# A change to a kernel

A Trainium2 kernel in Tile for eight cores. Each change is traced through the code before it is run; then its result is given, and at the end why.

## The inputs

From the reference program:

~~~python
D_MODEL = 2048
BATCH = 1
SEQ = 256
DEPTH = 2
N_MIXERS = 2
N_CONF = (DEPTH + 1) // 2
N_MAMBA = DEPTH // 2
CONF_KERNEL = 31
D_FF = 4 * D_MODEL
MB_EXPAND = 2
D_INNER = MB_EXPAND * D_MODEL
MB_HEADDIM = 64
MB_HEADS = D_INNER // MB_HEADDIM
MB_GROUPS = 8
MB_HPG = MB_HEADS // MB_GROUPS
MB_STATE = 128
MB_CONV = 4
MB_CHUNK = 128
MB_CONV_CH = D_INNER + 2 * MB_GROUPS * MB_STATE
MB_IN_COLS = 2 * D_INNER + 2 * MB_GROUPS * MB_STATE + MB_HEADS
EPS = 1e-6
kernel_name = "hybrid_conformer_conv_mamba2_ssd_adaln"
_drawn_inputs = setup_float32
def setup_float32(seed: int = 0) -> dict:
    key = jax.random.key(0)
    ks = jax.random.split(key, 32)
    f32 = jnp.float32
    def nrm(k, shape, scale):
        return jax.random.normal(k, shape, f32) * scale
    dt0 = jnp.exp(jax.random.uniform(ks[20], (N_MAMBA, MB_HEADS), f32, np.log(1e-3), np.log(1e-1)))
    dt_bias = dt0 + jnp.log(-jnp.expm1(-dt0))
    a_log = jnp.log(jax.random.uniform(ks[21], (N_MAMBA, MB_HEADS), f32, 1.0, 16.0))
    return {
        "x": nrm(ks[0], (BATCH, SEQ, D_MODEL), 1.0),
        "c": nrm(ks[1], (BATCH, D_MODEL), 1.0),
        "w_mod": nrm(ks[2], (DEPTH, D_MODEL, 6 * D_MODEL), 0.5 * D_MODEL ** -0.5),
        "b_mod": nrm(ks[3], (DEPTH, 6 * D_MODEL), 0.02),
        "norm_mix_g": 1.0 + nrm(ks[4], (DEPTH, D_MODEL), 0.02),
        "norm_mlp_g": 1.0 + nrm(ks[5], (DEPTH, D_MODEL), 0.02),
        "final_norm_g": 1.0 + nrm(ks[6], (D_MODEL,), 0.02),
        "cf_w_pw1": nrm(ks[7], (N_CONF, D_MODEL, 2 * D_MODEL), D_MODEL ** -0.5),
        "cf_b_pw1": nrm(ks[8], (N_CONF, 2 * D_MODEL), 0.02),
        "cf_w_dw": nrm(ks[9], (N_CONF, CONF_KERNEL, D_MODEL), CONF_KERNEL ** -0.5),
        "cf_b_dw": nrm(ks[10], (N_CONF, D_MODEL), 0.02),
        "cf_ln_g": 1.0 + nrm(ks[11], (N_CONF, D_MODEL), 0.02),
        "cf_ln_b": nrm(ks[12], (N_CONF, D_MODEL), 0.02),
        "cf_w_pw2": nrm(ks[13], (N_CONF, D_MODEL, D_MODEL), D_MODEL ** -0.5),
        "cf_b_pw2": nrm(ks[14], (N_CONF, D_MODEL), 0.02),
        "mb_w_in": nrm(ks[15], (N_MAMBA, D_MODEL, MB_IN_COLS), D_MODEL ** -0.5),
        "mb_conv_w": nrm(ks[16], (N_MAMBA, MB_CONV, MB_CONV_CH), MB_CONV ** -0.5),
        "mb_conv_b": nrm(ks[17], (N_MAMBA, MB_CONV_CH), 0.02),
        "mb_dt_bias": dt_bias,
        "mb_a_log": a_log,
        "mb_d": 1.0 + nrm(ks[18], (N_MAMBA, MB_HEADS), 0.02),
        "mb_norm_g": 1.0 + nrm(ks[19], (N_MAMBA, D_INNER), 0.02),
        "mb_w_out": nrm(ks[22], (N_MAMBA, D_INNER, D_MODEL), D_INNER ** -0.5),
        "mlp_w1": nrm(ks[23], (DEPTH, D_MODEL, D_FF), D_MODEL ** -0.5),
        "mlp_w2": nrm(ks[24], (DEPTH, D_FF, D_MODEL), D_FF ** -0.5),
    }
def setup_float32(seed=0):
    import zlib
    import numpy as np
    out = dict(_drawn_inputs(seed))
    spreads = {}
    factors = {'norm_mix_g': 6.126,
     'norm_mlp_g': 4.384,
     'final_norm_g': 7.93,
     'cf_b_pw1': 8.0,
     'cf_b_dw': 6.936,
     'cf_ln_g': 8.0,
     'cf_ln_b': 8.0,
     'cf_b_pw2': 8.0,
     'mb_conv_b': 54.687,
     'mb_d': 64.0,
     'mb_norm_g': 64.0}
    for name, (base, spread) in spreads.items():
        noise = np.random.default_rng([zlib.crc32(name.encode()), seed]).standard_normal(out[name].shape)
        drawn = base * np.exp(spread * noise) if base else spread * noise
        out[name] = __import__('jax').numpy.asarray(drawn.astype(out[name].dtype))
    for name, factor in factors.items():
        out[name] = (out[name] * factor).astype(out[name].dtype)
    return out
def setup_inputs():
    return {k: jnp.asarray(v).astype(jnp.bfloat16) for k, v in setup_float32(0).items()}
~~~

## The kernel

This version passes the check below. Parts that the changes do not touch are left out, as marked.

~~~python
from concourse import mybir
import concourse.bass as bass
G8 = [list(range(8))]
AX = ("core_a", "core_b", "hbm")
BF = mybir.dt.bfloat16
F32 = mybir.dt.float32
I32 = mybir.dt.int32
ET = mybir.EngineType
ACT = mybir.ActivationFunctionType
ALU = mybir.AluOpType
EPS = 1e-6
NRING = 12
# ... lines 13 to 32 left out
def kernel(tc, ins, outs):
# ... lines 34 to 45 left out
    ):
        nc.allow_non_contiguous_dma(reason="small vectors").__enter__()
        def mmps(shape, dt=F32):
            return psA.tile(shape, dt, name="mm", tag="mm")
        def smps(shape, dt=F32):
            return psB.tile(shape, dt, name="sm", tag="sm")
# ... lines 52 to 61 left out
        def col_chunk(src, c0, nm):
            w = ring.tile([128, 16, 256], BF, name="w", tag="w")
            v = src.rearrange("(k p) c -> p k c", p=128)
            for q in range(4):
                wdma(w[:, 4 * q:4 * q + 4, :], v[:, 4 * q:4 * q + 4, c0])
            return w
        def row_chunk(src, kt, c0, n, nm):
            w = ring.tile([128, kt, n], BF, name="w", tag="w")
            v = src.rearrange("(k p) c -> p k c", p=128)
            step = kt // 4
            for q in range(4):
                wdma(w[:, q * step:(q + 1) * step, :], v[:, q * step:(q + 1) * step, c0:c0 + n])
            return w
        identb = cp.tile([128, 128], BF, name="identb")
        identf = cp.tile([128, 128], F32, name="identf")
        triu = cp.tile([128, 128], F32, name="triu")
        trilb = cp.tile([128, 128], BF, name="trilb")
        triub = cp.tile([128, 128], BF, name="triub")
        onesf = cp.tile([128, 128], F32, name="onesf")
# ... lines 81 to 87 left out
        VC = cp.tile([6, 768], BF, name="VC")
# ... lines 89 to 116 left out
        trilf = t1p.tile([128, 128], F32, name="trilf")
# ... lines 118 to 130 left out
        def mod_chunk(i, s):
            return col_chunk(wm[i], bass.ds(pid * 256 + s * 2048, 256), f"m{i}{s}")
# ... lines 133 to 145 left out
        w1 = [col_chunk(ins["mlp_w1"][0], slice(256 * q, 256 * q + 256), "w1") for q in range(4)]
        csg = cp.tile([16, 128], F32, name="csg")
        chl = cp.tile([16, 2, 128], BF, name="chl")
        scT = cp.tile([128, 16, 2], BF, name="scT")
# ... lines 150 to 153 left out
        pt = smps([128, 2, 16], BF)
        for j in range(2):
            nc.tensor.transpose(pt[:, j, :], chl[:, j, :], identb[0:16, 0:16])
        nc.vector.tensor_copy(scT[:], pt[:].rearrange("p j k -> p k j"))
        def columns(V, rows, n, name):
            pt_ = smps([128, n, rows + rows % 2], BF)
            for j in range(n):
                nc.tensor.transpose(pt_[:, j, 0:rows], V[:, 128 * j:128 * j + 128], identb[0:rows, 0:rows])
            cl = cp.tile([128, n, rows], F32, name=name)
# ... lines 163 to 165 left out
        diag = wp.tile([128, 62, 128], BF, name="diag", tag="diag")
        dq = [[], []]
        for a in range(2):
            for j in range(31):
                dq[j % 5 == 4].append(2 * j + a)
        def diags(n, eng):
            for _ in range(min(n, len(dq[eng]))):
                j = dq[eng].pop(0)
                sc_ = dwc[:, j % 2, j // 2:j // 2 + 1]
                if eng:
                    nc.scalar.activation(diag[:, j, :], identb[:], ACT.Copy, scale=sc_)
                else:
                    nc.vector.tensor_scalar(diag[:, j, :], identb[:], sc_, None, ALU.mult)
        mod = [cp.tile([128, 6, 2], F32, name=f"mod{i}") for i in range(2)]
        Gs = cp.tile([128, 4, 2], F32, name="Gs")
        def mod_mm(i, s, w, split=False):
            if split:
                pss = [smps([128, 2]) for _ in range(2)]
                for k in range(16):
                    for a in range(2):
                        nc.tensor.matmul(pss[a][:], lhsT=w[:, k, a * 128:a * 128 + 128], rhs=scT[:, k, :],
                                         start=(k == 0), stop=(k == 15))
                pss = [p_[:] for p_ in pss]
            else:
                ps = smps([128, 2, 2])
                for a in range(2):
                    for k in range(16):
                        nc.tensor.matmul(ps[:, a, :], lhsT=w[:, k, a * 128:a * 128 + 128], rhs=scT[:, k, :],
                                         start=(k == 0), stop=(k == 15))
                pss = [ps[:, a, :] for a in range(2)]
            for a in range(2):
                nc.vector.tensor_scalar(mod[i][:, s, a:a + 1], pss[a][:, 0:1], colsA[:, a, 6 * i + s:6 * i + s + 1], pss[a][:, 1:2],
                                        ALU.add, ALU.add)
            if s in (1, 4):
                g = colsA[:, :, 12 + i] if s == 1 else colsB[:, :, i]
                nc.vector.scalar_tensor_tensor(out=Gs[:, 2 * i + (s == 4), :], in0=mod[i][:, s, :], scalar=1.0, in1=g,
                                               op0=ALU.add, op1=ALU.mult)
        mpay = wp.tile([128, 4], F32, name="mpay")
        mall = wp.tile([128, 8, 4], F32, name="mall")
        sall = [wp.tile([128, 8, 2], F32, name=f"sall{t}") for t in range(2)]
# ... lines 206 to 209 left out
        sq_junk = wp.tile([128, 2048], BF, name="sqj", tag="la0")
        u0 = wp.tile([128, 16, 2, 128], BF, name="u0", tag="u0")
        def x_sq(t):
            ss = tp.tile([128, 2], F32, name="ss")
            for q in range(2):
                nc.scalar.activation(sq_junk[:, 0:1024], xt[:, t, 1024 * q:1024 * q + 1024], ACT.Square, accum_out=ss[:, q:q + 1])
            return ss
        def x_rs(ss):
            rs = tp.tile([128, 1], F32, name="rs")
            nc.vector.tensor_add(rs[:], ss[:, 0:1], ss[:, 1:2])
            nc.vector.tensor_scalar(rs[:], rs[:], 1.0 / 2048, EPS, ALU.mult, ALU.add)
            nc.gpsimd.tensor_tensor(rs[:], rs[:], mhalf[:], ALU.pow)
            return rs
        def x_xn(t, rs):
            xn = wp.tile([128, 2048], BF, name=f"xn{t}", tag=f"xn{t}")
            nc.vector.tensor_scalar(xn[:], xt[:, t, :], rs[:], None, ALU.mult)
            return xn
        def x_tr(t, xn):
            for q in range(2):
                px = mmps([128, 8, 128], BF)
                for j in range(8):
                    nc.tensor.transpose(px[:, j, :], xn[:, (8 * q + j) * 128:(8 * q + j + 1) * 128], identb[:])
                if q == 0:
                    nc.vector.tensor_copy(u0[:, 8 * q:8 * q + 8, t, :], px[:])
                else:
                    nc.scalar.copy(u0[:, 8 * q:8 * q + 8, t, :], px[:])
# ... lines 236 to 240 left out
        mod_mm(0, 1, w_sc, True)
# ... lines 242 to 245 left out
        mod_mm(0, 0, w_sh, True)
# ... lines 247 to 251 left out
        def u0_apply(t, lo, hi):
            for kt in range(lo, hi):
                R, a = kt // 2, kt % 2
                if kt % 3 == 2:
                    nc.scalar.activation(u0[:, kt, t], u0[:, kt, t], ACT.Identity, scale=mall[:, R, a:a + 1], bias=mall[:, R, 2 + a:3 + a])
                else:
                    nc.vector.tensor_scalar(u0[:, kt, t], u0[:, kt, t], mall[:, R, a:a + 1], mall[:, R, 2 + a:3 + a], ALU.mult, ALU.add)
# ... lines 259 to 263 left out
        la = [wp.tile([128, 8, 2, 128], BF, name=f"la{t}", tag=f"la{t}") for t in range(2)]
        c_la = [opn(f"l{t}", [la[t][:]]) for t in range(2)]
        gt_ = wp.tile([128, 2, 8, 2, 132], BF, name="gath", tag="xt")
# ... lines 267 to 269 left out
        for t in range(2):
            rt_ = wp.tile([128, 2, 8, 128], BF, name=f"recv{t}", tag=f"xn{t}")
            recvs.append([rt_[:, a] for a in range(2)])
        c_x = [opn("x0", recvs[0], 2), None]
        dtb = cp.tile([128, 8], BF, name="dtb")
        alog = cp.tile([128, 8], BF, name="alog")
        dsk = cp.tile([128, 4], BF, name="dsk")
        fg = cp.tile([128, 256], BF, name="fg")
        nc.gpsimd.memset(VC[:], 0.0)
        nc.gpsimd.dma_start(out=dtb[:], in_=ins["mb_dt_bias"][:, :].to_broadcast([128, 8]))
        nc.gpsimd.dma_start(out=alog[:], in_=ins["mb_a_log"][:, :].to_broadcast([128, 8]))
        dv = ins["mb_d"][:, :].rearrange("o (a s) -> o s a", s=2)
        for s in range(2):
            nc.gpsimd.dma_start(out=dsk[64 * s:64 * s + 64, :], in_=dv[:, s, :].to_broadcast([64, 4]))
        nc.gpsimd.dma_start(out=fg[:], in_=ins["final_norm_g"][:].unsqueeze(0).to_broadcast([128, 256]))
        cw, cb = ins["mb_conv_w"][0], ins["mb_conv_b"]
        nc.gpsimd.dma_start(out=VC[0:4, 0:512], in_=cw[:, bass.ds(pid * 512, 512)])
        nc.gpsimd.dma_start(out=VC[4:5, 0:512], in_=cb[:, bass.ds(pid * 512, 512)])
        nc.gpsimd.dma_start(out=VC[5:6, 0:512], in_=ins["mb_norm_g"][:, :])
        for j in range(2):
            nc.gpsimd.dma_start(out=VC[0:4, 512 + 128 * j:640 + 128 * j], in_=cw[:, bass.ds(pid * 128 + 4096 + 1024 * j, 128)])
# ... lines 291 to 296 stand in the diff
            w = wg if half else wa
            pvs[t][half] = mmps([128, 2, 128])
            for m in range(2):
                for k in range(16):
                    nc.tensor.matmul(pvs[t][half][:, m, :], lhsT=w[:, k, m * 128:m * 128 + 128], rhs=u0[:, k, t, :],
                                     start=(k == 0), stop=(k == 15))
                if hook and m == 0:
                    hook()
            if half == 1:
                for m in range(2):
                    sg = tp.tile([128, 128], F32, name="sg")
                    nc.scalar.activation(sg[:], pvs[t][1][:, m, :], ACT.Sigmoid, bias=colsA[:, m, 15:16])
                    nc.vector.scalar_tensor_tensor(out=vb[m][:, 30 + 128 * t:158 + 128 * t], in0=pvs[t][0][:, m, :],
                                                   scalar=colsA[:, m, 14:15], in1=sg[:], op0=ALU.add, op1=ALU.mult)
        def x_res(t):
            ph = smps([128, 2, 128], BF)
            for a in range(2):
                nc.tensor.transpose(ph[:, a, :], xl[:, t, a * 128:(a + 1) * 128], identb[:])
            nc.scalar.copy(hT[t][0][:], ph[:])
        def rowdiag(cols_, n, scale):
            dg = tp.tile([128, n, 128], F32, name=f"dg{n}")
            for j in range(n):
                nc.vector.tensor_scalar(dg[:, j, :], identf[:], cols_[:, j:j + 1], scale, ALU.mult, ALU.mult)
            return dg
        def rowmm(dg, n):
            pb = smps([128, n, 128])
            nc.tensor.matmul(pb[:], lhsT=onesf[:], rhs=dg[:], start=True, stop=True)
            return pb
        def rowbc(cols_, n, tag, scale=1.0, pool=None):
            pb = rowmm(rowdiag(cols_, n, scale), n)
            rb = (pool or tp).tile([128, n, 128], F32, name=f"rb{n}{tag}")
            nc.vector.tensor_copy(rb[:], pb[:])
            return rb
        spay = [wp.tile([128, 2], F32, name=f"spay{t}") for t in range(2)]
        lpay = [wp.tile([128, 2, 128], BF, name=f"lpay{t}") for t in range(2)]
        ys, ybs = [], []
        for t in range(2):
            ys.append(wp.tile([128, 2, 128], F32, name=f"y{t}", tag=f"y{t}"))
            ybs.append(wp.tile([128, 2, 2, 128], BF, name=f"yb{t}", tag=f"yb{t}"))
        def dwconv_mm(t, a):
            pc = mmps([128, 128])
# ... lines 338 to 341 left out
        def dwconv_post(t, a, pc):
            nc.vector.tensor_scalar(ys[t][:, a, :], pc[:], colsB[:, a, 2:3], None, ALU.add)
            nc.scalar.activation(ybs[t][:, 1, a], pc[:], ACT.Square, bias=colsB[:, a, 2:3])
# ... lines 345 to 347 left out
        def ln_stats(t):
            pst = smps([128, 2])
# ... lines 350 to 352 left out
            nc.vector.tensor_scalar(spay[t][:], pst[:], 1.0 / 2048, None, ALU.mult)
            inc = c_st[t].remote_dma_broadcast_einops(sall[t][:], spay[t][:], remote_sem=c_st[t].sems[0], repeat="R p f -> S p R f")
            c_st[t].wait_inc(c_st[t].sems[0], inc, acquire=[sall[t][:]])
        def ln_p1(t, hook=None):
            st = tp.tile([128, 2], F32, name="st")
            nc.vector.tensor_reduce(st[:], sall[t][:].rearrange("p r f -> p f r"), mybir.AxisListType.X, ALU.add)
            va = tp.tile([128, 1], F32, name="va")
            nc.vector.tensor_scalar(va[:], st[:, 0:1], st[:, 0:1], st[:, 1:2], ALU.mult, ALU.subtract)
            nc.vector.tensor_scalar(va[:], va[:], -1.0, EPS, ALU.mult, ALU.add)
            rr = tp.tile([128, 2], F32, name="rr")
# ... lines 363 to 365 left out
        def ln_p2(t, c, dg):
            rb = rowmm(dg, 2)
            yn = t1p.tile([128, 2, 128], F32, name="yn")
            nc.vector.tensor_mul(yn[:], ys[t][:], rb[:, 0:1, :].broadcast_to([128, 2, 128]))
            nc.vector.tensor_sub(yn[:], yn[:], rb[:, 1:2, :].broadcast_to([128, 2, 128]))
            for a in range(2):
                nc.scalar.activation(lpay[t][:, a, :], yn[:, a, :], ACT.Silu, scale=colsB[:, a, 3:4], bias=colsB[:, a, 4:5])
            inc = c.remote_dma_broadcast_einops(la[t][:], lpay[t][:], remote_sem=c.sems[0], repeat="R p a f -> S p R a f")
            c.wait_inc(c.sems[0], inc, acquire=[la[t][:]])
        def send_a(t, h, i, which, a):
            if a == 0:
                nc.vector.tensor_copy(pays[t][:, :, 128:129], mod[i][:, 0 if which == 0 else 3, :].unsqueeze(2))
            nc.vector.tensor_scalar(pays[t][:, a, 0:128], h[:, a, :], Gs[:, 2 * i + which, a:a + 1], None, ALU.mult)
            nc.scalar.activation(hs[t][:, a, :], h[:, a, :], ACT.Square)
        def send_b(t, c):
            pay = pays[t]
            pst = smps([128, 1])
# ... lines 383 to 388 left out
        hs = [wp.tile([128, 2, 128], BF, name=f"hs{t}") for t in range(2)]
# ... lines 390 to 393 left out
        def norm_r1(t, nm):
            st = tp.tile([128, 1], F32, name="st1")
            nc.vector.tensor_reduce(st[:], gath[t][:, :, 0, 130:132], mybir.AxisListType.XY, ALU.add)
            ms = tp.tile([128, 1], F32, name="ms")
            nc.vector.tensor_scalar(ms[:], st[:], 1.0 / 2048, EPS, ALU.mult, ALU.add)
            rc = wp.tile([128, 1], F32, name=f"rc{t}_{nm}")
            rsqrt(rc[:], ms[:])
            return rc, rowdiag(rc, 1, 1.0 / 16)
        def norm_r2(t, dg):
            pb = rowmm(dg, 1)
            rb = wp.tile([128, 1, 128], F32, name=f"rb1h{t}")
            nc.vector.tensor_copy(rb[:], pb[:])
            return rb
        pb2 = cp.tile([128, 2], F32, name="pb2")
        hb = [wp.tile([128, 2, 128], F32, name=f"hb{t}") for t in range(2)]
        def pw2(t):
            pm = [mmps([128, 128]) for m in range(2)]
            for m in range(2):
# ... lines 412 to 414 left out
                nc.vector.scalar_tensor_tensor(out=hT[t][1][:, m, :], in0=pm[m][:], scalar=mod[0][:, 2, m:m + 1], in1=hb[t][:, m, :],
                                               op0=ALU.mult, op1=ALU.add)
# ... lines 417 to 433 left out
        warm = cp.tile([1, 8], F32, name="warm")
        dgA = ln_p1(0, lambda: dwconv_post(1, 1, pcB))
        nc.scalar.activation(warm[:], onesf[0:1, 0:8], ACT.Silu)
        ln_stats(1)
        ln_p2(0, c_la[0], dgA)
        mod_mm(0, 2, w_g1)
        nc.vector.tensor_mul(pb2[:], colsB[:, :, 5], mod[0][:, 2, :])
        for t in range(2):
            for a in range(2):
                nc.vector.tensor_scalar(hb[t][:, a, :], hT[t][0][:, a, :], pb2[:, a:a + 1], None, ALU.add)
        mod_mm(0, 4, w_m4)
        dgB = ln_p1(1)
        mod_mm(0, 3, w_m3)
# ... lines 447 to 449 left out
        c_x[1] = opn("x1", recvs[1], 2)
        parts = [None, None]
        def mk_parts(t):
            pt_ = wp.tile([128, 2, 8, 128], BF, name=f"part{t}", tag=f"la{t}")
            parts[t] = [pt_[:, a] for a in range(2)]
        def evac_norm(t, ps, n, rb):
            tm = tp.tile([128, 2, 128], F32, name="tm")
            sc = tp.tile([128, 2], F32, name="shc")
            nc.vector.tensor_copy(sc[:, 0:n], ps[:, 0:n, 128])
            nc.vector.tensor_mul(tm[:, 0:n, :], ps[:, 0:n, 0:128], rb[:].broadcast_to([128, n, 128]))
# ... lines 460 to 464 left out
        hid = [wp.tile([128, 8, 128], BF, name=f"hid{t}") for t in range(2)]
        def mlp1(t, w1, nm, ev=None):
            def evac(q):
                tm, sc = evac_norm(t, pss[q], 2, rb)
                r_ = tp.tile([128, 2, 128], F32, name="rl")
                for j in range(2):
                    nc.scalar.activation(r_[:, j, :], tm[:, j, :], ACT.Relu, bias=sc[:, j:j + 1])
                nc.scalar.activation(hid[t][:, 2 * q:2 * q + 2, :], r_[:], ACT.Square)
            pss = []
            for q in range(4):
                ps = mmps([128, 2, 129])
                for j in range(2):
                    mm_k16(ps[:, j, :], w1[q], j, gath[t])
                pss.append(ps)
                if q == 0:
                    _, dg = norm_r1(t, nm)
                if q == 1:
                    rb = norm_r2(t, dg)
                    evac(0)
                if q:
                    evac(q)
                for f in (ev or {}).get(q, ()):
                    f()
        def a2a(t, a, c):
            inc = c.remote_dma_broadcast_einops(recvs[t][a], parts[t][a], remote_sem=c.sems[a], rearrange="R p S f -> S p R f")
            c.wait_inc(c.sems[a], inc, acquire=[recvs[t][a]])
        def evac_part(t, a, q, ps):
            if q == 0:
                nc.vector.tensor_copy(parts[t][a][:, 4 * q:4 * q + 4, :], ps[:])
            else:
                nc.scalar.copy(parts[t][a][:, 4 * q:4 * q + 4, :], ps[:])
        def mlp2(t, a, w2, c, hook=None):
            for q in range(2):
                ps = mmps([128, 4, 128])
                for j in range(4):
                    S = 4 * q + j
                    for k in range(8):
                        c0 = (S % 2) * 256 + a * 128
                        nc.tensor.matmul(ps[:, j, :], lhsT=w2[S // 2][:, k, c0:c0 + 128], rhs=hid[t][:, k, :],
                                         start=(k == 0), stop=(k == 7))
                evac_part(t, a, q, ps)
                if hook:
                    hook()
            a2a(t, a, c)
        def reduce_(t, a):
            rd = tp.tile([128, 128], F32, name=f"rd{a}")
            nc.vector.tensor_reduce(rd[:], recvs[t][a].rearrange("p r f -> p f r"), mybir.AxisListType.X, ALU.add)
            return rd
        def residual(t, a, hin, hout, g):
            rd = reduce_(t, a)
            nc.vector.scalar_tensor_tensor(out=hout[:, a, :], in0=rd[:], scalar=g[:, a:a + 1], in1=hin[:, a, :],
                                           op0=ALU.mult, op1=ALU.add)
        w_05 = mod_chunk(0, 5)
        w2 = [row_chunk(ins["mlp_w2"][0], 8, 512 * q, 512, "w2") for q in range(4)]
        w_11 = mod_chunk(1, 1)
        w_10 = mod_chunk(1, 0)
        w_12 = mod_chunk(1, 2)
        mk_parts(0)
        mk_parts(1)
        mlp1(0, w1, "0")
        c_g[0] = opn("g0", [gath[0]])
        colsC = columns(VC, 6, 6, "colsC")
        diagm = wp.tile([128, 24, 128], BF, name="diagm", tag="u0")
        dmq = list(range(24))
        def mk_diagm():
            for j in range(6):
                k = dmq.pop(0)
                if j % 2:
                    nc.scalar.activation(diagm[:, k, :], identb[:], ACT.Copy, scale=colsC[:, k // 4, k % 4:k % 4 + 1])
                else:
                    nc.vector.tensor_scalar(diagm[:, k, :], identb[:], colsC[:, k // 4, k % 4:k % 4 + 1], None, ALU.mult)
        mod_mm(0, 5, w_05)
        mlp2(0, 0, w2, c_x[0], mk_diagm)
        mlp2(0, 1, w2, c_x[0], mk_diagm)
        mod_mm(1, 1, w_11)
        g20, g11 = mod[0][:, 5, :], mod[1][:, 2, :]
        def resid(t, a, v, g, i, which):
            def f():
                residual(t, a, hT[t][v], hT[t][v + 1], g)
                send_a(t, hT[t][v + 1], i, which, a)
            return f
        def send(t, x=True):
            def f():
                send_b(t, c_g[t])
# ... lines 549 to 559 stand in the diff
        wBC = ring.tile([128, 16, 256], BF, name="w", tag="w")
        wiv = wi.rearrange("(k p) c -> p k c", p=128)
        for b in range(2):
            for q in range(2):
                wdma(wBC[:, 8 * q:8 * q + 8, 128 * b:128 * b + 128], wiv[:, 8 * q:8 * q + 8, bass.ds(pid * 128 + 8192 + 1024 * b, 128)])
        wX = [col_chunk(wi, bass.ds(pid * 512 + 4096 + 256 * q, 256), "wx") for q in range(2)]
        wZ = [col_chunk(wi, bass.ds(pid * 512 + 256 * q, 256), "wz") for q in range(2)]
        MB = wp.tile([128, 62, 128], BF, name="MB", tag="diag")
        mbf = MB[:].rearrange("p a b -> p (a b)")
        mo = 0
        def carve(*shape):
            nonlocal mo
            n = 1
            for d in shape:
                n *= d
            v = mbf[:, mo:mo + n]
            mo += n
            if len(shape) == 2:
                return v.rearrange("p (a b) -> p a b", a=shape[0])
            return v
        xbc = carve(6, 259)
        mo += 2
        nc.vector.memset(xbc[:, :, 0:3], 0.0)
        Abc = cp.tile([128, 8], F32, name="Abc")
        nc.scalar.activation(Abc[:], alog[:], ACT.Exp)
        nc.vector.tensor_scalar(Abc[:], Abc[:], -1.0, None, ALU.mult)
        dskf = cp.tile([128, 4], F32, name="dskf")
        nc.vector.tensor_copy(dskf[:], dsk[:])
        xc = [carve(6, 128) for t in range(2)]
# ... lines 589 to 602 stand in the diff
            for k in range(16):
                nc.tensor.matmul(pd[:, 0, :], lhsT=g[:, k // 2, k % 2, 0:128], rhs=wdt[:, k, :], start=(k == 0), stop=(k == 15))
            for k in range(16):
                nc.tensor.matmul(pd[:, 1, :], lhsT=g[:, k // 2, k % 2, 128:129].broadcast_to([128, 128]), rhs=wdt[:, k, :],
                                 start=(k == 0), stop=(k == 15))
            return pd
        rbs = [None, None]
        def dt_post(t, pd, rc):
            db = tp.tile([128, 8], F32, name="db")
            nc.vector.tensor_add(db[:], pd[:, 1, :], dtb[:])
            dr = tp.tile([128, 8], F32, name="dr")
            nc.vector.tensor_scalar(dr[:], pd[:, 0, :], rc[:], 1.0 / 16, ALU.mult, ALU.mult)
            nc.vector.tensor_add(dr[:], dr[:], db[:])
            na = tp.tile([128, 8], F32, name="na")
            nc.vector.tensor_scalar(na[:], dr[:], -1.0, None, ALU.mult)
            nc.vector.tensor_tensor(na[:], na[:], dr[:], ALU.min)
            nc.scalar.activation(na[:], na[:], ACT.Exp)
            nc.scalar.activation(na[:], na[:], ACT.Ln, bias=1.0)
            nc.vector.scalar_tensor_tensor(out=dts[t][:], in0=dr[:], scalar=0.0, in1=na[:], op0=ALU.max, op1=ALU.add)
            da = tp.tile([128, 8], F32, name="da")
# ... lines 623 to 628 stand in the diff
                mm_k16(ps[:, j, :], w, j, gath[t])
            return ps
        def xbc_post(t, m0, ps):
            tm, sc = evac_norm(t, ps, 2, rbs[t])
            for j in range(2):
                nc.scalar.activation(xbc[:, m0 + j, 3 + 128 * t:131 + 128 * t], tm[:, j, :], ACT.Identity, bias=sc[:, j:j + 1])
        def w_conv(t, m0):
            pc = mmps([128, 2, 128])
            for j in range(2):
                for tap in range(4):
                    nc.tensor.matmul(pc[:, j, :], lhsT=diagm[:, 4 * (m0 + j) + tap, :],
                                     rhs=xbc[:, m0 + j, 128 * t + tap:128 * t + tap + 128], start=(tap == 0), stop=(tap == 3))
            for j in range(2):
                nc.scalar.activation(xc[t][:, m0 + j, :], pc[:, j, :], ACT.Silu, bias=colsC[:, m0 + j, 4:5])
        def z_post(t, q, ps):
# ... lines 644 to 714 stand in the diff
                nc.tensor.matmul(pst[:], lhsT=ysqs[t][:, a, :], rhs=onesb[:], start=(a == 0), stop=(a == 3))
            ms = tp.tile([128, 1], F32, name="msm")
            nc.vector.tensor_scalar(ms[:], pst[:], 1.0 / 512, EPS, ALU.mult, ALU.add)
            rc = tp.tile([128, 1], F32, name="rcm")
            rsqrt(rc[:], ms[:])
            return rowdiag(rc, 1, 1.0 / 16)
        def ssd_rb(dg):
            pb = rowmm(dg, 1)
# ... lines 723 to 729 stand in the diff
                    S = 4 * q + j
                    for k in range(4):
# ... lines 732 to 750 stand in the diff
        resid(1, 1, 1, g20, 1, 0)()
        pZ0 = w_main(0, wZ[0])
# ... lines 753 to 801 stand in the diff
        def mk_g2b():
            mod_mm(1, 5, w_15)
            g2d = t1p.tile([128, 2, 128], F32, name="dg2")
            for a in range(2):
                nc.vector.tensor_scalar(g2d[:, a, :], identf[:], mod[1][:, 5, a:a + 1], None, ALU.mult)
            pg2 = smps([128, 2, 128])
            nc.tensor.matmul(pg2[:], lhsT=onesf[:], rhs=g2d[:], start=True, stop=True)
            nc.scalar.copy(g2b[:], pg2[:])
        def mk_htok(t):
            ph = smps([128, 2, 128])
            for a in range(2):
                nc.tensor.transpose(ph[:, a, :], hT[t][3][:, a, :], identf[:])
            nc.scalar.copy(htok[t][:], ph[:])
        ov = out[0].rearrange("(t p) d -> t p d", p=128)
        fpay = [wp.tile([128, 260], BF, name=f"fpay{t}") for t in range(2)]
        fa_ = wp.tile([128, 2, 8, 260], BF, name="fall", tag="u0")
        fall = [fa_[:, t] for t in range(2)]
        for t in range(2):
            nc.vector.memset(fpay[t][:, 256:260], 0.0)
        def mlp2f(t, a, c):
            for q in range(2):
                ps = mmps([128, 4, 128])
                for cc_ in range(2):
                    for k in range(8):
                        nc.tensor.matmul(ps[:, 2 * cc_:2 * cc_ + 2, :], lhsT=hid[t][:, k, :],
                                         rhs=w2b[2 * q + cc_][:, k, :].rearrange("p (s f) -> p s f", s=2)[:, :, a * 128:a * 128 + 128],
                                         start=(k == 0), stop=(k == 7))
                evac_part(t, a, q, ps)
            a2a(t, a, c)
        hfs = [wp.tile([128, 2, 128], F32, name=f"hf{t}", tag=f"y{t}") for t in range(2)]
        sqs = [wp.tile([128, 2], F32, name=f"sqf{t}") for t in range(2)]
        def fin_a(t, a):
# ... lines 834 to 837 left out
            jk = tp.tile([128, 128], BF, name="jk")
            nc.scalar.activation(jk[:], hf[:, a, :], ACT.Square, accum_out=sqs[t][:, a:a + 1])
            nc.vector.tensor_mul(fpay[t][:, a * 128:a * 128 + 128], hf[:, a, :], fg[:, a * 128:a * 128 + 128])
        def fin_send(t, c):
            sq1 = tp.tile([128, 1], F32, name="sqs")
# ... lines 843 to 847 left out
        def fin_out(t):
            st = tp.tile([128, 1], F32, name="stf")
            nc.vector.tensor_reduce(st[:], fall[t][:, :, 256:258], mybir.AxisListType.XY, ALU.add)
            rc = tp.tile([128, 1], F32, name="rcf")
            nc.vector.tensor_scalar(rc[:], st[:], 1.0 / 2048, EPS, ALU.mult, ALU.add)
            nc.gpsimd.tensor_tensor(rc[:], rc[:], mhalf[:], ALU.pow)
            ot = ring.tile([128, 8, 256], BF, name=f"ot{t}", tag="w")
            nc.vector.tensor_scalar(ot[:], fall[t][:, :, 0:256], rc[:], None, ALU.mult)
# ... lines 856 to 859 left out
        mlp1(0, w1b, "1", {2: [resid(1, 0, 2, g11, 1, 1)], 3: [resid(1, 1, 2, g11, 1, 1)]})
        send(1)()
        mk_cf()
        mk_g2b()
        mlp2f(0, 0, c_x[0])
        mk_htok(0)
        mlp2f(0, 1, c_x[0])
        mk_htok(1)
        mlp1(1, w1b, "1", {1: [lambda: fin_a(0, 0)], 2: [lambda: fin_a(0, 1), lambda: fin_send(0, c_f[0])]})
        c_f[1] = opn("g1", [fall[1]])
        mlp2f(1, 0, c_x[1])
        fin_out(0)
        mlp2f(1, 1, c_x[1])
# ... lines 873 to 876 left out
~~~

## The check

Each version is built for the chip and then run in the instruction-level simulator with its race detector on. The run must end, and the outputs must be finite and agree with the reference within bounds. A version can fail by a data race, a semaphore race, a deadlock, NaN or inf, wrong values, a read of memory that it has not written, or a refusal by the build. The simulator fills memory that was never written with NaN and refuses most reads of bytes that still belong to an earlier tile. Tile gives a tile its slot at its first write; tiles of one tag take their slots in the order in which the code first writes them, while other ready work may be reordered; a deadlock over slots is found when the kernel is built.

## Change 1, to the kernel above

~~~diff
--- before.py
+++ after.py
@@ -291,6 +291,8 @@
             nc.gpsimd.dma_start(out=VC[4:5, 512 + 128 * j:640 + 128 * j], in_=cb[:, bass.ds(pid * 128 + 4096 + 1024 * j, 128)])
         nc.gpsimd.tensor_copy(triub[:], triu[:])
         nc.gpsimd.tensor_copy(trilb[:], trilf[:])
+        maskneg = cp.tile([128, 128], BF, name="maskneg")
+        nc.gpsimd.tensor_scalar(maskneg[:], trilf[:], -1e30, None, ALU.mult)
         hT = [[wp.tile([128, 2, 128], F32, name=f"hT{t}_{v}", tag=f"hT{t}_{v % 2}") for v in range(4)] for t in range(2)]
         pvs = [[None, None], [None, None]]
         def pw1(t, half, hook=None):
@@ -549,11 +551,10 @@
                 c_x[t] = opn(f"x{t}", recvs[t], 2)
             return f
         mod_mm(1, 0, w_10)
-        mlp1(1, w1, "0", {1: [resid(0, 0, 1, g20, 1, 0)], 2: [resid(0, 1, 1, g20, 1, 0)], 3: [send(0)]})
+        mlp1(1, w1, "0", {1: [resid(0, 0, 1, g20, 1, 0)], 2: [resid(0, 1, 1, g20, 1, 0)]})
+        mod_mm(1, 2, w_12)
+        send(0)()
         c_g[1] = opn("g1", [gath[1]])
-        mod_mm(1, 2, w_12)
-        mlp2(1, 0, w2, c_x[1])
-        mlp2(1, 1, w2, c_x[1])
         wi = ins["mb_w_in"][0]
         wdt = cp.tile([128, 16, 8], BF, name="wdt")
         wdma(wdt[:], wi.rearrange("(k p) c -> p k c", p=128)[:, :, bass.ds(pid * 8 + 10240, 8)])
@@ -589,14 +590,9 @@
         zs = [carve(4, 128) for t in range(2)]
         xdt = [carve(8, 64) for t in range(2)]
         scr = [carve(8, 128) for t in range(2)]
+        xde = wp.tile([128, 8, 64], BF, name="xde")
         dts = [wp.tile([128, 8], F32, name=f"dt{t}") for t in range(2)]
         dA = [wp.tile([128, 2, 8], BF, name=f"dA{t}") for t in range(2)]
-        state_bias = wp.tile([128, 8], F32, name="stb")
-        wout = [row_chunk(ins["mb_w_out"][0], 4, 1024 * q, 1024, "wo") for q in range(2)]
-        w_14 = mod_chunk(1, 4)
-        w_13 = mod_chunk(1, 3)
-        w1b = [col_chunk(ins["mlp_w1"][1], slice(256 * q, 256 * q + 256), "w1") for q in range(4)]
-        w_15 = mod_chunk(1, 5)
         def w_dt(t):
             g = gath[t]
             pd = smps([128, 2, 8])
@@ -623,6 +619,7 @@
             nc.vector.tensor_mul(da[:], dts[t][:], Abc[:])
             nc.vector.tensor_copy(dA[t][:, 0, :], da[:])
             nc.vector.tensor_sub(dA[t][:, 1, :], da[:], dA[t][:, 0, :])
+            nc.vector.tensor_scalar(ndA[t][:], dA[t][:], -1.0, None, ALU.mult)
         def w_main(t, w):
             ps = mmps([128, 2, 129])
             for j in range(2):
@@ -644,71 +641,87 @@
             tm, sc = evac_norm(t, ps, 2, rbs[t])
             for j in range(2):
                 nc.scalar.activation(zs[t][:, 2 * q + j, :], tm[:, j, :], ACT.Silu, bias=sc[:, j:j + 1])
-        acs = [wp.tile([128, 8], F32, name=f"acs{t}") for t in range(2)]
-        def ssd_cum(t):
-            pa = smps([128, 2, 8])
-            for j in range(2):
-                nc.tensor.matmul(pa[:, 0, :], lhsT=triub[:], rhs=dA[t][:, j, :], start=(j == 0), stop=(j == 1))
-            if t == 0:
-                for j in range(2):
-                    nc.tensor.matmul(pa[:, 1, :], lhsT=trilb[:], rhs=dA[t][:, j, :], start=(j == 0), stop=(j == 1))
-                nc.vector.tensor_copy(state_bias[:], pa[:, 1, :])
-            nc.vector.tensor_copy(acs[t][:], pa[:, 0, :])
+        ndA = [wp.tile([128, 2, 8], BF, name=f"ndA{t}") for t in range(2)]
+        est = wp.tile([128, 8], F32, name="est")
+        diagD = wp.tile([128, 4, 128], BF, name="diagD")
+        for a in range(4):
+            nc.gpsimd.tensor_scalar(diagD[:, a, :], identb[:], dskf[:, a:a + 1], None, ALU.mult)
         def ssd_x(t):
             px = smps([128, 4, 128], BF)
             for a in range(4):
                 nc.tensor.transpose(px[:, a, :], xc[t][:, a, :], identb[:])
             nc.vector.tensor_mul(xdt[t], px[:].rearrange("p a (s f) -> p (a s) f", s=2),
                                  dts[t][:].unsqueeze(2).broadcast_to([128, 8, 64]))
-        def ssd_scores(t):
-            cbm = []
-            for s in range(t + 1):
-                pcb = smps([128, 128])
-                nc.tensor.matmul(pcb[:], lhsT=xc[s][:, 4, :], rhs=xc[t][:, 5, :], start=True, stop=True)
-                cm = tp.tile([128, 128], BF, name=f"cb{s}")
-                if s == t:
-                    nc.vector.tensor_mul(cm[:], pcb[:], triu[:])
-                else:
-                    nc.scalar.copy(cm[:], pcb[:])
-                cbm.append(cm)
+        def ssd_end():
+            pa = smps([128, 8])
+            for j in range(2):
+                nc.tensor.matmul(pa[:], lhsT=trilb[:], rhs=dA[0][:, j, :], start=(j == 0), stop=(j == 1))
+            return pa
+        def ssd_mm(t):
+            pcb = smps([128, 128])
+            nc.tensor.matmul(pcb[:], lhsT=xc[t][:, 4, :], rhs=xc[t][:, 5, :], start=True, stop=True)
+            pbs = []
             for hh in range(2):
                 pbc = mmps([128, 4, 128])
+                nc.tensor.matmul(pbc[:], lhsT=identb[:], rhs=maskneg[:].unsqueeze(1).broadcast_to([128, 4, 128]), start=True, stop=False)
+                for j in range(2):
+                    nc.tensor.matmul(pbc[:], lhsT=triub[:], rhs=ndA[t][:, j, 4 * hh:4 * hh + 4].unsqueeze(2).broadcast_to([128, 4, 128]),
+                                     start=False, stop=False)
                 for q in range(4):
                     h = 4 * hh + q
                     for j in range(2):
                         nc.tensor.matmul(pbc[:, q, :], lhsT=dA[t][:, j, h:h + 1].broadcast_to([128, 128]), rhs=triub[:],
-                                         start=(j == 0), stop=(j == 1))
-                for s in range(t, -1, -1):
-                    ex = tp.tile([128, 4, 128], BF, name="ex")
-                    if s == t:
-                        sg = tp.tile([128, 4, 128], F32, name="seg")
-                        for q in range(4):
-                            h = 4 * hh + q
-                            nc.vector.tensor_scalar(sg[:, q, :], pbc[:, q, :], acs[t][:, h:h + 1], 0.0, ALU.subtract, ALU.min)
-                        nc.scalar.activation(ex[:], sg[:], ACT.Exp)
-                    else:
-                        for q in range(4):
-                            h = 4 * hh + q
-                            nc.scalar.activation(ex[:, q, :], pbc[:, q, :], ACT.Exp, bias=state_bias[:, h:h + 1])
-                    nc.vector.tensor_mul(scr[s][:, 4 * hh:4 * hh + 4, :], ex[:], cbm[s][:].unsqueeze(1).broadcast_to([128, 4, 128]))
+                                         start=False, stop=(q == 3 and j == 1))
+                pbs.append(pbc)
+            return pcb, pbs
+        def ssd_exp(t, pp):
+            pcb, pbs = pp
+            cm = tp.tile([128, 128], BF, name="cb")
+            nc.vector.tensor_copy(cm[:], pcb[:])
+            for hh in range(2):
+                ex = tp.tile([128, 4, 128], BF, name="ex")
+                nc.scalar.activation(ex[:], pbs[hh][:], ACT.Exp)
+                nc.vector.tensor_mul(scr[t][:, 4 * hh:4 * hh + 4, :], ex[:], cm[:].unsqueeze(1).broadcast_to([128, 4, 128]))
+        yoff = wp.tile([128, 4, 128], BF, name="yoff")
+        def ssd_off_mm():
+            pcb = smps([128, 128])
+            nc.tensor.matmul(pcb[:], lhsT=xc[0][:, 4, :], rhs=xc[1][:, 5, :], start=True, stop=True)
+            cb = tp.tile([128, 128], BF, name="cb01")
+            nc.vector.tensor_copy(cb[:], pcb[:])
+            prow = mmps([128, 4, 128])
+            for h in range(8):
+                for j in range(2):
+                    nc.tensor.matmul(prow[64 * (h % 2):64 * (h % 2) + 64, h // 2, :], lhsT=dA[1][:, j, h:h + 1].broadcast_to([128, 64]),
+                                     rhs=triub[:], start=(j == 0), stop=(j == 1))
+            er = t1p.tile([128, 4, 128], F32, name="er")
+            nc.scalar.activation(er[:], prow[:], ACT.Exp)
+            return cb, er
+        def ssd_off(cb, er):
+            po = mmps([128, 4, 128])
+            for a in range(4):
+                nc.tensor.matmul(po[:, a, :], lhsT=xde[:].rearrange("p h f -> p (h f)")[:, 128 * a:128 * a + 128], rhs=cb[:], start=True, stop=True)
+            nc.vector.tensor_mul(yoff[:], po[:], er[:])
         yns = [wp.tile([128, 4, 128], BF, name=f"ynm{t}") for t in range(2)]
         ysqs = [t1p.tile([128, 4, 128], BF, name="ysq") for t in range(2)]
         def ssd_y(t):
             py = mmps([128, 4, 128])
-            for h in range(8):
-                for s in range(t + 1):
-                    nc.tensor.matmul(py[64 * (h % 2):64 * (h % 2) + 64, h // 2, :], lhsT=xdt[s][:, h, :], rhs=scr[s][:, h, :],
-                                     start=(s == 0), stop=(s == t))
+            if t:
+                nc.tensor.matmul(py[:], lhsT=identb[:], rhs=yoff[:], start=True, stop=False)
+            for a in range(4):
+                nc.tensor.matmul(py[:, a, :], lhsT=diagD[:, a, :], rhs=xc[t][:, a, :], start=(t == 0), stop=False)
+                for h in (2 * a, 2 * a + 1):
+                    nc.tensor.matmul(py[64 * (h % 2):64 * (h % 2) + 64, a, :], lhsT=xdt[t][:, h, :], rhs=scr[t][:, h, :],
+                                     start=False, stop=(t == 0 or a == 3))
+            return py
+        def ssd_gate(t, py):
             yg = t1p.tile([128, 4, 128], F32, name="t1")
+            nc.vector.tensor_mul(yg[:], py[:], zs[t])
+            nc.scalar.activation(ysqs[t][:], yg[:], ACT.Square)
             for a in range(4):
-                nc.vector.scalar_tensor_tensor(out=yg[:, a, :], in0=xc[t][:, a, :], scalar=dskf[:, a:a + 1], in1=py[:, a, :],
-                                               op0=ALU.mult, op1=ALU.add)
-            return yg
-        def ssd_gate(t, yg):
-            nc.vector.tensor_mul(yg[:], yg[:], zs[t])
-            for a in range(4):
-                nc.scalar.activation(yns[t][:, a, :], yg[:, a, :], ACT.Copy, scale=colsC[:, a, 5:6])
-            nc.scalar.activation(ysqs[t][:], yg[:], ACT.Square)
+                if a < 2:
+                    nc.vector.tensor_scalar(yns[t][:, a, :], yg[:, a, :], colsC[:, a, 5:6], None, ALU.mult)
+                else:
+                    nc.scalar.activation(yns[t][:, a, :], yg[:, a, :], ACT.Copy, scale=colsC[:, a, 5:6])
         def ssd_norm(t):
             pst = smps([128, 1])
             for a in range(4):
@@ -723,7 +736,8 @@
             rb = tp.tile([128, 1, 128], F32, name="rb1m")
             nc.vector.tensor_copy(rb[:], pb[:])
             return rb
-        def w_out(t, a, c, rb):
+        def w_out_mm(t, a):
+            pss = []
             for q in range(2):
                 ps = mmps([128, 4, 128])
                 for j in range(4):
@@ -732,19 +746,34 @@
                         c0 = (S % 4) * 256 + a * 128
                         nc.tensor.matmul(ps[:, j, :], lhsT=wout[S // 4][:, k, c0:c0 + 128], rhs=yns[t][:, k, :],
                                          start=(k == 0), stop=(k == 3))
-                nc.vector.tensor_mul(parts[t][a][:, 4 * q:4 * q + 4, :], ps[:], rb[:].broadcast_to([128, 4, 128]))
-            a2a(t, a, c)
+                pss.append(ps)
+            return pss
+        def w_out_ev(t, a, pss, rb):
+            for q in range(2):
+                nc.vector.tensor_mul(parts[t][a][:, 4 * q:4 * q + 4, :], pss[q][:], rb[:].broadcast_to([128, 4, 128]))
+            a2a(t, a, c_x[t])
+        def warmup(f):
+            nc.scalar.activation(warm[:], onesf[0:1, 0:8], f)
+        mlp2(1, 0, w2, c_x[1])
         pd = w_dt(0)
         rc, dg = norm_r1(0, "m")
-        pBC = w_main(0, wBC)
+        mlp2(1, 1, w2, c_x[1])
         rbs[0] = norm_r2(0, dg)
         dt_post(0, pd, rc)
+        wout = [row_chunk(ins["mb_w_out"][0], 4, 1024 * q, 1024, "wo") for q in range(2)]
+        w_14 = mod_chunk(1, 4)
+        w_13 = mod_chunk(1, 3)
+        w1b = [col_chunk(ins["mlp_w1"][1], slice(256 * q, 256 * q + 256), "w1") for q in range(4)]
+        w_15 = mod_chunk(1, 5)
+        pBC = w_main(0, wBC)
         xbc_post(0, 4, pBC)
+        pa = ssd_end()
+        nc.scalar.activation(est[:], pa[:], ACT.Exp)
+        warmup(ACT.Silu)
         pX0 = w_main(0, wX[0])
+        resid(1, 0, 1, g20, 1, 0)()
         w_conv(0, 4)
-        ssd_cum(0)
         xbc_post(0, 0, pX0)
-        resid(1, 0, 1, g20, 1, 0)()
         pX1 = w_main(0, wX[1])
         w_conv(0, 0)
         xbc_post(0, 2, pX1)
@@ -753,49 +782,58 @@
         w_conv(0, 2)
         send(1)()
         z_post(0, 0, pZ0)
-        ssd_scores(0)
         pZ1 = w_main(0, wZ[1])
         ssd_x(0)
+        nc.vector.tensor_mul(xde[:], xdt[0], est[:].unsqueeze(2).broadcast_to([128, 8, 64]))
         z_post(0, 1, pZ1)
+        pp = ssd_mm(0)
+        ssd_exp(0, pp)
         c_g[0] = opn("g0", [gath[0]])
         mod_mm(1, 4, w_14)
         pd = w_dt(1)
-        yg = ssd_y(0)
         rc, dg = norm_r1(1, "m")
         pBC = w_main(1, wBC)
-        ssd_gate(0, yg)
         rbs[1] = norm_r2(1, dg)
         dt_post(1, pd, rc)
+        warmup(ACT.Silu)
+        py = ssd_y(0)
         xbc_post(1, 4, pBC)
+        ssd_gate(0, py)
         pX0 = w_main(1, wX[0])
         dgm = ssd_norm(0)
         w_conv(1, 4)
-        ssd_cum(1)
         xbc_post(1, 0, pX0)
         pX1 = w_main(1, wX[1])
-        rbm = ssd_rb(dgm)
         w_conv(1, 0)
         xbc_post(1, 2, pX1)
-        w_out(0, 0, c_x[0], rbm)
-        w_out(0, 1, c_x[0], rbm)
+        po0 = w_out_mm(0, 0)
+        rbm = ssd_rb(dgm)
+        w_out_ev(0, 0, po0, rbm)
         w_conv(1, 2)
-        ssd_scores(1)
+        po1 = w_out_mm(0, 1)
+        w_out_ev(0, 1, po1, rbm)
+        pp = ssd_mm(1)
+        ssd_exp(1, pp)
+        ssd_x(1)
+        cb01, er = ssd_off_mm()
         pZ0 = w_main(1, wZ[0])
-        ssd_x(1)
+        ssd_off(cb01, er)
         z_post(1, 0, pZ0)
+        resid(0, 0, 2, g11, 1, 1)()
         pZ1 = w_main(1, wZ[1])
+        py = ssd_y(1)
+        z_post(1, 1, pZ1)
+        ssd_gate(1, py)
         mod_mm(1, 3, w_13)
-        yg = ssd_y(1)
-        z_post(1, 1, pZ1)
-        ssd_gate(1, yg)
-        resid(0, 0, 2, g11, 1, 1)()
         resid(0, 1, 2, g11, 1, 1)()
+        dgm = ssd_norm(1)
         send(0)()
-        dgm = ssd_norm(1)
         c_g[1] = opn("g1", [gath[1]])
+        po0 = w_out_mm(1, 0)
         rbm = ssd_rb(dgm)
-        w_out(1, 0, c_x[1], rbm)
-        w_out(1, 1, c_x[1], rbm)
+        w_out_ev(1, 0, po0, rbm)
+        po1 = w_out_mm(1, 1)
+        w_out_ev(1, 1, po1, rbm)
         w2b = [row_chunk(ins["mlp_w2"][1], 8, 512 * q, 512, "w2") for q in range(4)]
         g2b = wp.tile([128, 2, 128], F32, name="g2b")
         htok = [wp.tile([128, 2, 128], F32, name=f"htok{t}", tag=f"yb{t}") for t in range(2)]
~~~

### Trace

1. Hunks in order.
- `maskneg` (BF, `cp`), a GpSimd product of `trilf` and -1e30.
- `send(0)` leaves `mlp1`'s hooks and follows `mod_mm(1, 2, w_12)`; `mlp2(1, …)` moves down.
- `xde` appears; `state_bias` goes; `wout`, `w_14`, `w_13`, `w1b`, `w_15` (ring tag `w`) load later.
- `dt_post` writes `ndA[t]`.
- SSD is rewritten: `est`, `diagD`, `yoff`, `er`, and sums in `pbc` and `py`. `acs` goes.
- `w_out` splits into `w_out_mm` and `w_out_ev`; `warmup` is added.
- The schedule of both token halves is reordered.

2. Names. Is each one bound and written before its first read? `dt_post` uses `ndA`, bound later in the text but before `dt_post(0, pd, rc)` is called. `diagD` reads `dskf`, written by `nc.vector.tensor_copy(dskf[:], dsk[:])`. `maskneg` reads `trilf` directly after `trilb` is copied from it. `warm` and `onesf` precede `warmup`. `wout` is assigned before `w_out_mm(0, 0)`, `w_14` before `mod_mm(1, 4, w_14)`, and `wX`, `wZ`, `wBC` keep their places. Every name has a writer.

3. Orientation of the mask. The lines that fill `trilf` and `triu` are left out. The removed code pins them down: `lhsT=triub` gave the inclusive cumulative sum, so triu[k,m]=1 for k<=m. `lhsT=trilb` gave the decay from s to the chunk end, which excludes s, so tril[k,m]=1 for k>m. Hence `maskneg[m,n]` is -1e30 for m>n and zero on the diagonal. Scores are [s,l], so s>l is masked, as the old `cbm` product with `triu` did.

4. `pbc` arithmetic. The tile is 4*128 fp32 = 2048 bytes, one bank. The first matmul has `start=True` over all 512 columns and 128 partitions and writes the mask. Two matmuls with `ndA` add -cum[s] for heads 4hh..4hh+3. For each q from 0 to 3, two matmuls each add cum[l] to their 128 columns with `start=False`. Is any start flag fired in between, clearing bits? None is, so every later product adds. Only q=3,j=1 has `stop`; the Trainium skill's PSUM page says that flag has no observable effect. The result is cum[l]-cum[s], or about -1e30, whose Exp is 0. Identity times mask adds only zeros to one finite value, and -1e30 fits BF, so no inf appears. At s=l the hi/lo parts cancel up to fp32 rounding, so losing the `min` with 0 is harmless.

5. The off-diagonal term. Formerly exp(cum1[l]+end[s]) multiplied CB. Now `est[s,h]` is exp(end), `xde = xdt[0]*est`, `cb` = B0^T C1 as [s,l]. For a=0 columns 0..127 of `(h f)` are heads 0 and 1, so `po` partitions 0-63 are head 0 and 64-127 head 1; a=3 gives heads 6 and 7. `prow` puts head h at partitions 64*(h%2), column block h//2: head 7 at 64-127, block 3. The layouts agree. Each prow group closes (j=0, j=1) before the next `start` clears the bits of its quadrants. `yoff` is po*er, with one PSUM input. The factorisation is the same quantity, and both exponents are non-positive, so nothing overflows.

6. `py`. For t=0, a=0: `diagD` with start=True writes block 0; heads 0 and 1 add on their 64 partitions. At a=1 start=True clears the whole bank's bits; does block 0 lose data? Bits only, and block 0 is finished. At a=3 likewise. Could another schedule put a=1's start before heads 0 and 1? The Tile notes give two TensorE instructions on one bank queue order, and the code issues them in the order needed. For t=1 a single start comes from `identb` with `yoff` over all 512 columns, and everything after adds. Skip term: `dsk` is BF data, so the diagonal is exact, and `xc` is already BF.

7. Operand rules. `maskneg`, `diagD` are GpSimd work on SBUF only. `yg = py*zs` and `yoff` each read one PSUM tensor. BF outputs go to SBUF. Broadcast operands are step 0 in free dimensions, with at most 512 columns. `ssd_gate` uses `colsC[:, a, 5:6]` as before. MB carve: 1556+1536+1024+1024+2048 = 7188 of 7936 columns; `xde` is outside it.

8. PSUM slots. Pool depths are left out. The most `mm` tiles held together are two, among others: `pZ0` with `po`; `pZ1` with `py`; `pBC` with `py`; two in `w_out_mm` or `ssd_mm`. `pw1` already holds two at once. `w_out_mm(0,0)` starts after `xbc_post(1, 2, pX1)` has read the last other tile, and `ssd_rb` takes an `sm` slot, so no cycle forms. For `sm`, `pd` is held across `norm_r2`: two tiles, as the split `mod_mm` needs. `pcb` is read by `ssd_exp` before the next `sm` tile of that block.

9. Weight ring, presumably 12 slots (`NRING = 12`). Before `wBC`: w1(4), w_05, w2(4), w_11, w_10, w_12 = 12. Does `wBC`, written ahead of `mlp2(1, …)`, need w2 freed? After `mlp1(1)` and `mod_mm(1, 2)` eight other slots are free; wBC, wX, wZ take five, wout and w_14 three. w2's four then serve w_13 and three of w1b. The last w1b takes w_14's slot after `mod_mm(1, 4)`, and w_15 takes wBC's after `w_main(1, wBC)`. Neither is read before that, so the chain has an end.

10. Exchanges. `send(0)` still follows both `resid(0, *, 1, …)`, so `x0` is reopened after `recvs[0]` is read. `c_g[1] = opn` follows the whole of `mlp1(1)`, the last reader of `gath[1]`. `w_dt(0)` follows `send(0)`. `c_g[0]` reopens after `pZ1` of t=0; the second reopening of `c_g[1]` follows `w_main(1, wZ[1])`. `resid(1, 0, 1)` follows both `mlp2(1, …)`; `resid(0, 0, 2)` follows `w_out_ev(0, 0)`. `w_out_ev` uses `c_x[t]` at call time: `c_x[0]` reopened in the first `send(0)`, `c_x[1]` in `send(1)`. The bodies of `opn` and the middle of `send_b` are left out.

11. Shared tags. `dg1` in `tp`: `norm_r1(1)`'s is consumed by `norm_r2` before `ssd_norm(0)` writes the next. `ysq`: the second is first written in `ssd_gate(1)`, after `ssd_norm(0)` read the first. `hT[0][3]` takes `hT[0][1]`'s slot after `resid(0, *, 1)`. Space: about 3 KiB of new `wp` tiles, plus `er`, `cb01` and `maskneg`, against the removed `seg`; no total can be formed.

12. Weighing. No fault was met. The riskiest new access is the accumulation in `py`, where a start covers 128 partitions and heads add on 64; for t=1 it is closed by the single `rhs=yoff[:], start=True`, for t=0 by each block finishing before the next start. What remains is unseen pool depth and SBUF space. The version is expected to pass.

Verdict before the run: it passes the check (chance of passing: 80 in 100).

### Result

The version read memory that it had not written, or went out of bounds.

~~~text
concourse.bass_interp.WorkerFailure: Worker process crashed during simulation: 1 (exit code 1), 2 (exit code 1), 3 (exit code 1), 4 (exit code 1), 5 (exit code 1), 6 (exit code 1), 7 (exit code 1), 8 (exit code 1)
Worker 1 raised RuntimeError: Attempt to read data for sbuf tensor mod1_253 (id: 45) accessed memory that's uninitialized
(The other workers' errors are in this exception's `raised`, and on stderr.)
~~~

## Trying a fix

The message says that mod1, the tile `mod[1]`, was read where nothing had been written. `resid(0, 0, 2, g11, 1, 1)()` calls `send_a` with i=1, which=1, a=0, and its first copy reads `mod[i][:, 0 if which == 0 else 3, :]`, row 3 of `mod[1]`. Only `mod_mm(1, 3, w_13)` writes that row. The old order ran it before both residuals; the change puts it after `pZ1`, `ssd_y(1)` and `ssd_gate(1, py)`, so the copy comes first. Rows 0 and 2 and `Gs` row 3 are written earlier. A repair must put the row-3 write before that copy. Moving `mod_mm` up keeps the early residual that the change wants; moving the residual down would also do. No other printed call has this slip.

~~~diff
--- before.py
+++ after.py
@@ -820,4 +820,5 @@
         ssd_off(cb01, er)
         z_post(1, 0, pZ0)
+        mod_mm(1, 3, w_13)
         resid(0, 0, 2, g11, 1, 1)()
         pZ1 = w_main(1, wZ[1])
@@ -825,5 +826,4 @@
         z_post(1, 1, pZ1)
         ssd_gate(1, py)
-        mod_mm(1, 3, w_13)
         resid(0, 1, 2, g11, 1, 1)()
         dgm = ssd_norm(1)
~~~

The shift row is then written before the copy in `send_a` reads it, and Tile orders the two. `mod_mm` needs one `sm` slot, and no printed `sm` tile is held there. `w_13` waits at most for w2's slots, which `mlp2(1, ...)` freed long before, and it is released sooner. The build already passed on space and slots. What remains is a fault that the stop hid, in the SSD sums of token half 1 or in the exchanges. Chance of passing: 86 in 100.

The patched version passed the check.

The pass confirms that column 3 of `mod[1]` now has its write before `send_a` copies it, and that no second fault showed in this check; the patched version was not run on a chip. The patch cures the fault. It gives up the change's late place for `mod_mm(1, 3, w_13)`, behind `ssd_gate(1, py)`. Moving the first residual below that call, the other place to mend, was not run.

## Why change 1 failed

The rule that decides the case comes from the code and the message: Tile orders a read after writes that the code has already issued, and here none existed for the column read. `mod[1]` is one tile, but each `mod_mm` call fills one column of it, so the earlier calls gave the copy nothing to wait for.

Before the change, `mod_mm(1, 3, w_13)` stood directly after `pZ1 = w_main(1, wZ[1])`, ahead of both residuals, and that order alone protected the copy.

A chip would be harmed (not run): the copy would put whatever bytes lay in that SBUF column into `pays[0]`, which `send(0)` sends on as the MLP shift for the first token half. The values would be wrong with no error.

The trace in hindsight. Step 10 stopped short. It visited the moved call and said "`resid(0, 0, 2)` follows `w_out_ev(0, 0)`", which is true but covers only the received parts. It did not open `send_a`, the second call inside `resid`, and so never asked which `mod[1]` columns it reads.

Step 2 asked whether each name is "bound and written before its first read" and closed with "Every name has a writer". That does not answer its question, which for column 3 of `mod[1]` has the answer no: a name with a writer says nothing about one column of a tile filled a column at a time. Only `mod_mm(1, 4, w_14)` was looked up there, for its weights.

The printed code showed it: the index in `send_a`, which = 1 in the moved call, and `mod_mm(1, 3, w_13)` below it in the added order. Step 12's "No fault was met" falls with this. The recounts in steps 4, 7 and 9 hold.

To carry over. When a call through a closure is moved earlier, expand it fully and list the slices it reads, with the index arguments put in. For a tile filled column by column, find the writer of each such column above the call's new place.
